# A change to a kernel

A Trainium2 kernel in raw Bass. Each change is traced through the code before it is run; then its result is given, and at the end why.

## The inputs

From the reference program:

~~~python
D_MODEL = 1024
BATCH = 1
SEQ = 512
DEPTH = 2
DEC_BATCH = 8
DEC_SEQ = 1
PAST_LEN = 1024
PAGE_SIZE = 128
HEAD_DIM = 64
D_MIX = D_MODEL
SB_HEADS = D_MIX // (4 * HEAD_DIM)
RET_HEADS = D_MIX // (4 * HEAD_DIM)
NSA_HEADS = D_MIX // (2 * HEAD_DIM)
NSA_KV = NSA_HEADS // 4
NSA_REP = NSA_HEADS // NSA_KV
D_SB = SB_HEADS * HEAD_DIM
D_RET = RET_HEADS * HEAD_DIM
D_NSA = NSA_HEADS * HEAD_DIM
D_NSA_KV = NSA_KV * HEAD_DIM
D_FF = 4 * D_MODEL
ROPE_THETA = 500000.0
ROT_DIM = HEAD_DIM // 4
RET_THETA = 10000.0
RET_CHUNK = 128
Q_BLOCK = 128
BLK_CMP = 32
BLK_SEL = 64
TOP_N = 16
WINDOW = 512
FORCE_SCORE = 1.0e4
NEG = -1.0e30
EPS = 1e-6
kernel_name = 'hymba_style_sb_retention_nsa_decoder_step'
~~~

The reference program's inputs, by name, type and shape:

~~~text
x_prompt: float32 [1, 512, 1024]
x_sample: float32 [8, 1, 1024]
cache_sb_k: float32 [2, 80, 128, 4, 64]
cache_sb_v: float32 [2, 80, 128, 4, 64]
cache_cmp_k: float32 [2, 80, 128, 2, 64]
cache_cmp_v: float32 [2, 80, 128, 2, 64]
cache_slc_k: float32 [2, 80, 128, 2, 64]
cache_slc_v: float32 [2, 80, 128, 2, 64]
state_win_k: float32 [2, 8, 512, 2, 64]
state_win_v: float32 [2, 8, 512, 2, 64]
state_ret: float32 [2, 8, 4, 64, 64]
page_table: int32 [8, 8]
norm1_g: float32 [2, 1024]
w_in: float32 [2, 1024, 3096]
nsa_q_norm: float32 [2, 64]
nsa_k_norm: float32 [2, 3, 64]
cmp_pos_k: float32 [2, 32, 64]
cmp_pos_v: float32 [2, 32, 64]
cmp_w_k: float32 [2, 64, 64]
cmp_w_v: float32 [2, 64, 64]
w_out: float32 [2, 1024, 1024]
norm2_g: float32 [2, 1024]
w_up: float32 [2, 1024, 4096]
w_down: float32 [2, 4096, 1024]
~~~

## The kernel

This version passes the check below. Parts that the changes do not touch are left out, as marked.

~~~python
import math
from contextlib import ExitStack
import numpy as np
import concourse.bass as bass
from concourse import mybir
F32 = mybir.dt.float32
BF16 = mybir.dt.bfloat16
I32 = mybir.dt.int32
ALU = mybir.AluOpType
ACT = mybir.ActivationFunctionType
AXX = mybir.AxisListType.X
P = 128
D = 1024
KD = D // P
SEQ, NB, DEPTH = 512, 8, 2
PAST, PAGE, NPAGE = 1024, 128, 8
HD = 64
TILES = SEQ // P + 1
TOK = SEQ + NB
# ... lines 20 to 22 left out
WIN = 512
N_IN = 3096
SB_Q, SB_K, SB_V = 0, 256, 512
R_Q, R_K, R_V, R_G = 768, 1024, 1280, 1536
N_Q, C_K, C_V, S_K, S_V, W_K, W_V, N_G = 1792, 2304, 2432, 2560, 2688, 2816, 2944, 3072
T_SBQ, T_SBK, T_RQ, T_RK, T_NQ, T_SK, T_WK = 0, 2, 4, 6, 8, 12, 13
PACK = {0: 0, 1: 512, 3: 896, 2: 1024}
PACKED = 1280
IT_WIN, IT_KW, IT_K, IT_VW, IT_V, IT_WO, IT_UP, IT_DN, N_ITEMS = 0, 6, 7, 15, 16, 24, 26, 34, 42
SLOTS = 3
# ... lines 33 to 60 left out
    for half, theta, cn, sn in ((32, 10000.0, "cos_r", "sin_r"), (8, 500000.0, "cos_n", "sin_n")):
# ... lines 62 to 93 left out
class Decoder:
    def __init__(self, nc, ctx, ins, outs, consts):
        self.nc, self.ctx, self.ins, self.outs, self.consts = nc, ctx, ins, outs, consts
        sb = self.sb
# ... lines 98 to 100 left out
        self.tt = sb("tt", [P, 14, TOK])
# ... lines 102 to 113 left out
        self.phi_k = sb("phi_k", [P, P])
        self.phi_v = sb("phi_v", [P, P])
        self.w_tail = sb("w_tail", [P, KD, 24])
        self.gates = sb("gates", [P, TILES, 24])
# ... lines 118 to 125 stand in the diff
        self.stat = sb("stat", [P, 75])
        self.scr = sb("scr", [P, 3200])
        self.pages = sb("pages", [P, NB], I32)
        self.row_f = sb("row_f", [P, NB])
        self.row_i = sb("row_i", [P, NB], mybir.dt.uint32)
        self.ps = ctx.enter_context(nc.psum_tensor("ps", [P, 8, 512], F32))
# ... lines 132 to 138 left out
        self.gathered = [[self.sem(f"slot{s}_{kind}_gathered") for kind in ("sb", "slc", "cmp")]
                         for s in range(SLOTS)]
# ... lines 141 to 145 left out
        self.freed = [None] * N_ITEMS
        self.issued = 0
    def sb(self, name, shape, dt=F32):
        return self.ctx.enter_context(self.nc.sbuf_tensor(name, shape, dt))
    def sem(self, name):
        s = self.ctx.enter_context(self.nc.semaphore(name))
        self.layer_sems.append(s)
        return s
    def c(self, name):
        s, w = CONST_AT[name]
        return self.cst[:, s:s + w]
# ... lines 157 to 160 left out
    def wait_item(self, eng, i, kinds=(0, 1, 2)):
        s = i % SLOTS
        if self.is_gather(i):
            n = sum(self.is_gather(j) for j in range(s, i + 1, SLOTS))
            for kind in kinds:
                eng.wait_ge(self.gathered[s][kind], 16 * n)
        else:
            eng.wait_ge(self.slot_ready[s], 16 * sum(self.loads_of(j) for j in range(s, i + 1, SLOTS)))
    def slot(self, i):
        return self.ring[:, i % SLOTS, :]
    def issue_until(self, sp, l, last):
        while self.issued < min(last, N_ITEMS):
            i = self.issued
            self.issued += 1
# ... lines 175 to 182 stand in the diff
            if i < IT_KW:
                src = a["w_in"][lay, :, i * 512:(i + 1) * 512].rearrange("o (k p) n -> p (o k) n", p=P)
                sp.dma_start(dst.rearrange("p (k n) -> p k n", k=KD), src).then_inc(ready, 16)
            elif i in (IT_KW, IT_VW):
                w = a["state_win_k" if i == IT_KW else "state_win_v"][lay]
                src = w.rearrange("o b (p j) g d -> p (o b) (j g d)", p=P)
                sp.dma_start(dst.rearrange("p (b n) -> p b n", b=NB), src).then_inc(ready, 16)
# ... lines 190 to 197 left out
            elif i < IT_DN:
                c = i - IT_UP
                src = a["w_up"][lay, :, c * 512:(c + 1) * 512].rearrange("o (k p) n -> p (o k) n", p=P)
                sp.dma_start(dst.rearrange("p (k n) -> p k n", k=KD), src).then_inc(ready, 16)
            else:
                n, q = divmod(i - IT_DN, 4)
                src = a["w_down"][lay, q * D:(q + 1) * D, n * 512:(n + 1) * 512]
# ... lines 205 to 212 stand in the diff
            src = self.ins[f"cache_{cache}_{kv}"].rearrange("l n (s i) h d -> (l n s) (i h d)", s=16)
            pool.indirect_dma_start(out=self.slot(i)[:, off:off + 8 * w], out_offset=None, in_=src,
                                    in_offset=bass.IndirectOffsetOnAxis(ap=self.row_i[:, b:b + 1], axis=0)
                                    ).then_inc(self.gathered[i % SLOTS][kind], 16)
# ... lines 217 to 239 left out
    def setup(self):
# ... lines 241 to 243 left out
        with nc.Block() as block:
# ... lines 245 to 255 left out
                sp.dma_start(self.x_res[0:NB, 4, :], a["x_sample"].rearrange("b s n -> (b s) n")).then_inc(loaded, 16)
                sp.wait_ge(loaded, 192)
# ... lines 258 to 265 stand in the diff
                dve.wait_ge(loaded, 192)
                dve.tensor_copy(self.ident_b[:], self.c("ident"))
# ... lines 268 to 290 left out
        def link(instr):
            n[0] += 1
            instr.then_inc(chain, 1)
            eng.wait_ge(chain, n[0])
# ... lines 295 to 300 left out
    def norm(self, name, gain, first=False):
# ... lines 302 to 305 left out
        squares, var_ready, root = (self.sem(name + s) for s in ("_squares", "_var", "_root"))
        scaled, turned, copied = (self.sem(name + s) for s in ("_scaled", "_turned", "_copied"))
        with nc.Block() as block:
            if first:
                @block.sync
                def _(sp):
# ... lines 312 to 335 left out
                    for kv in "kv":
                        src = a[f"state_win_{kv}"][lay, :, 1:WIN].rearrange("o b w g d -> (o b) (w g d)")
                        dst = o[f"s_win_{kv}"][lay, :, 0:WIN - 1].rearrange("o b w g d -> (o b) (w g d)")
# ... lines 339 to 381 left out
            def _(pe):
                ident = self.c("ident")
# ... lines 384 to 401 left out
    def project(self):
        nc, l, pj = self.nc, self.l, self.proj
        mm_done, out_ready = self.sem("proj_mm"), self.sem("proj_out")
        turned, t_copied = self.sem("qk_turned"), self.sem("qk_copied")
# ... lines 406 to 412 stand in the diff
        rsv = rs.rearrange("p (t h) -> p t h", t=TILES)
        tmp70 = self.scr[:, 2496:2566]
        sq = self.spare[:, 0:896].rearrange("p (h d) -> p h d", d=HD)
        e_rg = self.scr[:, 0:1280].rearrange("p (t n) -> p t n", t=TILES)
# ... lines 417 to 422 left out
        with nc.Block() as block:
# ... lines 424 to 427 left out
            def _(pe):
                ident = self.c("ident")
# ... lines 430 to 584 left out
        o, l, pj = self.outs, self.l, self.proj
        lay = bass.ds(l, 1)
        for name, c0, w in (("sb_k", SB_K, 256), ("sb_v", SB_V, 256), ("cmp_k", C_K, P), ("cmp_v", C_V, P),
                            ("slc_k", S_K, P), ("slc_v", S_V, P), ("win_k", W_K, P), ("win_v", W_V, P)):
# ... lines 589 to 596 left out
        nc, pj = self.nc, self.proj
        z_ready, abs_ready, ln_ready, l_ready = (self.sem(s) for s in ("sb_z", "sb_abs", "sb_ln", "sb_softplus"))
# ... lines 599 to 685 left out
    def retention(self):
        nc, pj, o = self.nc, self.proj, self.outs
        s_ready, copied, masked, pv_done = (self.sem(s) for s in ("ret_inner", "ret_copied", "ret_masked", "ret_pv"))
        st_mm, st_ready, var_ready, root = (self.sem(s) for s in ("ret_state_mm", "ret_state", "ret_var", "ret_root"))
# ... lines 690 to 694 left out
        with nc.Block() as block:
# ... lines 696 to 769 left out
            def _(sp):
                sp.wait_ge(st_ready, 1)
                dst = o["p_ret"][bass.ds(self.l, 1)].rearrange("o b h d e -> d (o b h) e")
# ... lines 773 to 775 left out
    def compress_prompt(self):
        nc, pj = self.nc, self.proj
        weighted, pooled, p_copied, mapped = (self.sem(s) for s in ("cp_weighted", "cp_pooled", "cp_copied",
                                                                    "cp_mapped"))
        kw = self.xt[:, 0:1024].rearrange("p (i n) -> p i n", i=8)
# ... lines 781 to 783 left out
        with nc.Block() as block:
# ... lines 785 to 798 left out
            def _(pe):
# ... lines 800 to 803 left out
                ins.then_inc(pooled, 1)
                pe.wait_ge(p_copied, 1)
                pe.matmul(self.ps[:, 1, 0:16], self.phi_k[:], pl[:, 0:16], start=True, stop=True)
                pe.matmul(self.ps[0:16, 2, 0:P], pl[:, 16:32], self.phi_v[:], start=True, stop=True
                          ).then_inc(mapped, 1)
# ... lines 809 to 816 stand in the diff
        osb = self.scr[0:32, 0:HD]
        orow = self.scr[0:NB, 128:384]
        sq = self.scr[0:NB, 384:640]
        mu, var, r, tmp = (self.small[0:NB, 4 * i:4 * i + 4] for i in range(4))
# ... lines 821 to 827 stand in the diff
                src = a["state_ret"][lay].rearrange("o b (x h) d e -> (h d) (o b) x e", h=2)
                for x in range(2):
# ... lines 830 to 836 stand in the diff
                                 src.partition_broadcast(HD)).then_inc(v_read, 16)
                with nc.allow_non_contiguous_dma("sample gates"):
                    sp.dma_start(self.gate_rows[:], s_g.rearrange("b (h c) -> (b h) c", c=3)).then_inc(v_read, 16)
                sp.wait_ge(v_read, 48)
                sp.wait_ge(st_new, 1)
                dst = o["s_ret"][lay].rearrange("o b (x h) d e -> (h d) (o b) x e", h=2)
                for x in range(2):
                    sp.dma_start(dst[:, :, x, :], st[:, :, x, :]).then_inc(self.outputs_done, 16)
                    self.n_out += 16
                sp.wait_ge(o_copied, 1)
                sp.dma_start(s_o, osb).then_inc(o_stored, 16)
                sp.wait_ge(o_stored, 16)
                sp.dma_start(orow, s_o.rearrange("(b h) d -> b (h d)", b=NB)).then_inc(o_read, 16)
                sp.wait_ge(o_read, 16)
# ... lines 851 to 863 stand in the diff
            def _(dve):
                link = self.linker(dve, "rs_dve_chain")
                dve.wait_ge(v_read, 48)
                kt = self.tt[:, T_RK:T_RK + 2, SEQ:TOK].rearrange("p x b -> p b x").unsqueeze(3).broadcast_to(
# ... lines 868 to 891 left out
            def _(act):
                act.wait_ge(var_ready, 1)
                act.activation(r, var, ACT.Ln).then_inc(root, 1)
                act.wait_ge(root, 1)
                act.activation(r, r, ACT.Exp, scale=-0.5).then_inc(root, 1)
            @block.tensor
            def _(pe):
                pe.wait_ge(built, 1)
# ... lines 900 to 906 stand in the diff
        nc, l = self.nc, self.l
# ... lines 908 to 914 left out
                        live.remove(g)
# ... lines 916 to 921 stand in the diff
                in_turn(pe, "pe")
# ... lines 923 to 932 left out
    def prompt_sparse(self):
        pj = self.proj
        qk_done, nmax_ready, exp_done, turned = (self.sem(s) for s in ("ns_qk", "ns_negmax", "ns_exp", "ns_turned"))
        copied = [self.sem("ns_copied_dve"), self.sem("ns_copied_act")]
        pv_done, o_read = self.sem("ns_pv"), self.sem("ns_o_read")
# ... lines 938 to 943 left out
        units = [(qt, br, h) for qt in range(4) for br in range(3) for h in range(8)]
        U = len(units)
# ... lines 946 to 948 left out
        def pe_steps(pe):
            for u in range(U + 2):
                if u < U:
# ... lines 952 to 962 left out
                    pe.matmul(s[:, nk - mask.shape[1]:nk], self.ident_b[:], mask, start=True, stop=True,
                              skip_group_check=True)
# ... lines 965 to 995 left out
        def copy_probs(eng, w):
# ... lines 997 to 1001 left out
            dst, src = pt[w % 2][0:k, 0:n], self.ps[0:k, 2, 0:n]
# ... lines 1003 to 1021 left out
        def dve_steps(dve):
            link = self.linker(dve, "ns_dve_chain")
            for u in range(U + 2):
# ... lines 1025 to 1033 left out
                if u >= 2 and (u - 2) % 8 == 7:
# ... lines 1035 to 1048 left out
                    if br == 0:
                        dve.tensor_tensor(acc, src, wb, ALU.mult).then_inc(o_read, 1)
                        dve.wait_ge(o_read, grp + 1)
                    else:
                        dve.tensor_tensor(ot, src, wb, ALU.mult).then_inc(o_read, 1)
                        dve.wait_ge(o_read, grp + 1)
                        link(dve.tensor_tensor(acc, acc, ot, ALU.add))
                yield
        return {"pe": pe_steps, "act": act_steps, "dve": dve_steps}
    def sample_cached(self):
        l, pj, ident = self.l, self.proj, self.c("ident")
# ... lines 1060 to 1094 stand in the diff
        p_new = scr[0:NB, 832:960]
# ... lines 1096 to 1158 stand in the diff
                      skip_group_check=True).then_inc(mapped, 1)
            yield
            q64 = self.q_nsa[:].rearrange("p b h -> p (b h)")
            pe.wait_ge(map_copied, 1)
            pe.matmul(self.ps[0:R, 6, 0:256], q64, kct, start=True, stop=True, skip_group_check=True)
            for j, blk in enumerate((T_SK, T_WK)):
                ins = pe.matmul(self.ps[0:R, 6, 256 + 8 * j:264 + 8 * j], q64, self.tt[:, blk, SEQ:TOK], start=True,
# ... lines 1166 to 1196 stand in the diff
            ins.then_inc(pt_done, 1)
            yield
# ... lines 1199 to 1210 left out
            pe.matmul(on, pj[0:NB, 4, W_V:W_V + P], p_new[:, 64:128], start=False, stop=False,
                      skip_group_check=True)
            self.wait_item(pe, IT_VW)
            w = self.slot(IT_VW)
            for b in range(NB):
                for j in range(4):
                    ins = pe.matmul(on[:, b * 8:b * 8 + 8], w[:, (b * 4 + j) * P:(b * 4 + j + 1) * P],
                                    pt_win[:, j * 64 + b * 8:j * 64 + b * 8 + 8], start=False, stop=False,
                                    skip_group_check=True)
            ins.then_inc(v_item_done, 1)
            yield
            for b in range(NB + 1):
# ... lines 1223 to 1233 stand in the diff
                                      w[:, i * 256 + x * P:i * 256 + (x + 1) * P],
# ... lines 1235 to 1244 stand in the diff
                    ins = pe.matmul(on[:, c * 8:c * 8 + 8], vc, pt_cmp[:, c * 8:c * 8 + 8], start=False,
                                    stop=(c == NB - 1), skip_group_check=True)
                    if c == NB - 1:
                        ins.then_inc(all_done, 1)
                if b < NB:
                    pe.wait_ge(v_pool_copied, b + 1)
                    pe.matmul(self.ps[0:32, 7, 0:P], plv, self.phi_v[:], start=True, stop=True,
                              skip_group_check=True).then_inc(v_mapped, 1)
                yield
        def copy_keys(eng, u):
            eng.wait_ge(turned, u + 1)
            if u >= 2:
                eng.wait_ge(scored, u - 1)
            if u % 2 == 0:
# ... lines 1259 to 1278 stand in the diff
            link(dve.tensor_tensor(masked.rearrange("p (b n) -> p b n", b=NB),
                                   self.ps[0:R, 6, 0:256].rearrange("p (b n) -> p b n", b=NB),
                                   own.unsqueeze(2).broadcast_to([R, NB, 32]), ALU.mult))
# ... lines 1282 to 1285 left out
            dve.tensor_reduce(few, masked[:, 0:16].rearrange("p (j b) -> p j b", j=2), AXX, ALU.add
                              ).then_inc(few_read, 1)
            dve.wait_ge(few_read, 1)
# ... lines 1289 to 1311 stand in the diff
            link(dve.tensor_reduce(sm(6), imp[:, 1:16], AXX, ALU.min))
            link(dve.tensor_scalar(t16[:, 1:16], imp[:, 1:16], sm(6), None, ALU.is_le))
# ... lines 1314 to 1328 stand in the diff
            link(dve.tensor_scalar(pwin, pwin, sm(10), None, ALU.mult))
            dve.wait_ge(s_exp, 1)
            link(dve.reciprocal(sm(13), sm(14)))
# ... lines 1332 to 1337 left out
            dve.tensor_copy(pt_slc, self.ps[:, 7, :]).then_inc(pt_read, 1)
            yield
            dve.wait_ge(pt_done, 2)
            dve.tensor_copy(pt_win, self.ps[:, 7, 0:256])
# ... lines 1342 to 1349 stand in the diff
            yield
        def act_steps(act):
            for u in range(U + 1):
                if u < U and u % 2 == 1:
# ... lines 1354 to 1380 stand in the diff
            for b in range(NB):
                act.wait_ge(v_pooled, b + 1)
                if b >= 1:
                    act.wait_ge(v_mapped, b)
                act.activation(plv, self.ps[:, 6, 32:64], ACT.Copy).then_inc(v_pool_copied, 1)
                act.wait_ge(v_mapped, b + 1)
# ... lines 1387 to 1400 stand in the diff
            self.gather(pool, IT_V)
            self.gather(pool, IT_V + 1)
# ... lines 1403 to 1411 stand in the diff
                                   ).then_inc(v_weighted, 1)
                if b + 2 < NB:
                    self.gather(pool, IT_V + b + 2)
                yield
        return {"pe": pe_steps, "act": act_steps, "dve": dve_steps, "pool": pool_steps}
    def output_projection(self):
        nc, l, pj = self.nc, self.l, self.proj
# ... lines 1419 to 1425 stand in the diff
            def _(sp):
                self.issue_until(sp, l, IT_UP + SLOTS)
                sp.wait_ge(self.shift_done, 32)
            @block.tensor
            def _(pe):
                ident = self.c("ident")
# ... lines 1432 to 1479 left out
            def _(dve):
                for n in range(2):
                    for t in range(TILES):
                        u, m = n * TILES + t, rows(t)
                        dve.wait_ge(mm_done, u + 1)
                        x = self.x_res[0:m, t, n * 512:(n + 1) * 512]
                        dve.tensor_tensor(x, x, self.ps[0:m, 4 + u % 4, :], ALU.add).then_inc(added, 1)
    def mlp_up(self):
        nc, l = self.nc, self.l
# ... lines 1489 to 1495 stand in the diff
            def _(sp):
                self.issue_until(sp, l, IT_DN + SLOTS)
# ... lines 1498 to 1525 left out
    def mlp_down(self):
        nc, l = self.nc, self.l
# ... lines 1528 to 1534 stand in the diff
            def _(sp):
                self.issue_until(sp, l, N_ITEMS)
            @block.tensor
            def _(pe):
                for n in range(2):
                    for q in range(4):
# ... lines 1541 to 1543 left out
                        for t in range(TILES):
# ... lines 1545 to 1547 left out
                            for k in range(8):
                                ins = pe.matmul(self.ps[0:m, bank(n, t), :], self.hid[:, q * 8 + k, cols(t)],
                                                w[:, k, :], start=(q == 0 and k == 0), stop=(q == 3 and k == 7),
                                                skip_group_check=True)
# ... lines 1552 to 1576 left out
def kernel(**inputs):
# ... lines 1578 to 1582 left out
    arrays, ins, outs = {}, {}, {}
# ... lines 1584 to 1586 left out
        ins[name] = nc.dram_tensor(f"in_{name}", a.shape, _mybir.dt.from_np(a.dtype), kind="ExternalInput").ap()
# ... lines 1588 to 1590 left out
    for name, shape in _OUTS:
        outs[name] = nc.dram_tensor(f"out_{name}", shape, F32, kind="ExternalOutput").ap()
# ... lines 1593 to 1595 left out
~~~

## The check

Each version is built for the chip and then run in the instruction-level simulator with its race detector on. The run must end, and the outputs must be finite and agree with the reference within bounds. A version can fail by a data race, a semaphore race, a deadlock, NaN or inf, wrong values, a read of memory that it has not written, or a refusal by the build. The simulator fills memory that was never written with NaN and refuses most reads of bytes that still belong to an earlier tile.

## Change 1, to the kernel above

~~~diff
--- before.py
+++ after.py
@@ -118,8 +118,7 @@
         self.pos8_k = sb("pos8_k", [P, 8, HD])
         self.pos8_v = sb("pos8_v", [P, 8, HD])
         self.q_nsa = sb("q_nsa", [P, NB, 8])
-        self.q_sb = sb("q_sb", [P, 2, NB, 2])
-        self.q_ret = sb("q_ret", [P, 544])
+        self.q_wide = sb("q_wide", [P, 544])
         self.small = sb("small", [P, 104])
         self.few = sb("few", [P, 82])
         self.gate_rows = sb("gate_rows", [NB * 8, 3])
@@ -175,8 +174,8 @@
             if self.is_gather(i):
                 continue
             if i >= SLOTS:
-                s, v = self.freed[i - SLOTS]
-                sp.wait_ge(s, v)
+                for s, v in self.freed[i - SLOTS]:
+                    sp.wait_ge(s, v)
             ready = self.slot_ready[i % SLOTS]
             dst, a = self.slot(i), self.ins
             lay = bass.ds(l, 1)
@@ -205,8 +204,8 @@
                 sp.dma_start(dst.rearrange("p (k n) -> p k n", k=KD),
                              src.rearrange("o (k p) n -> p (o k) n", p=P)).then_inc(ready, 16)
     def gather(self, pool, i):
-        s, v = self.freed[i - SLOTS]
-        pool.wait_ge(s, v)
+        for s, v in self.freed[i - SLOTS]:
+            pool.wait_ge(s, v)
         kv = "k" if i < IT_VW else "v"
         b = i - (IT_K if kv == "k" else IT_V)
         for kind, (cache, off, w) in enumerate((("sb", 0, 256), ("slc", 2048, 128), ("cmp", 3072, 128))):
@@ -258,8 +257,6 @@
             @block.vector
             def _(dve):
                 dve.memset(self.q_nsa[:], 0.0)
-                dve.memset(self.q_sb[:], 0.0)
-                dve.memset(self.q_ret[:], 0.0)
                 dve.memset(self.phi_k[:], 0.0)
                 dve.memset(self.phi_v[:], 0.0)
                 dve.memset(self.stat[:], 1.0).then_inc(zeroed, 1)
@@ -406,7 +403,7 @@
         ret_ready, q_ready, k_ready = self.sem("ret_roped"), self.sem("nsa_q_ready"), self.sem("nsa_k_ready")
         exps, var_ready, root, rs_ready = (self.sem(s) for s in ("gate_exp", "head_var", "head_root", "head_rstd"))
         for c in range(6):
-            self.freed[c] = (mm_done, TILES * (c + 1))
+            self.freed[c] = ((mm_done, TILES * (c + 1)),)
         ms = self.stat[:, 5:75]
         msv = ms.rearrange("p (t h) -> p t h", t=TILES)
         rs = self.scr[:, 2576:2646]
@@ -809,8 +806,8 @@
     def retention_sample(self):
         nc, pj, o, a, l = self.nc, self.proj, self.outs, self.ins, self.l
         lay = bass.ds(l, 1)
-        built, v_stored, v_read, st_new, o_mm, o_copied, o_stored, o_read, var_ready, root = (
-            self.sem(s) for s in ("rs_queries", "rs_v_stored", "rs_v_read", "rs_state", "rs_mm", "rs_copied",
+        cleared, built, v_stored, v_read, st_new, o_mm, o_copied, o_stored, o_read, var_ready, root = (
+            self.sem(s) for s in ("rs_cleared", "rs_queries", "rs_v_stored", "rs_v_read", "rs_state", "rs_mm", "rs_copied",
                                   "rs_o_stored", "rs_o_read", "rs_var", "rs_root"))
         st = self.xt[:, 0:1024].rearrange("p (b x e) -> p b x e", b=NB, x=2)
         vb = self.xt[:, 1024:2048].rearrange("p (b x e) -> p b x e", b=NB, x=2)
@@ -821,7 +818,7 @@
         s_v = self.nc.dram_tensor("scratch_ret_v", [NB, 256], F32, kind="Internal").ap()
         s_o = self.nc.dram_tensor("scratch_ret_o", [32, HD], F32, kind="Internal").ap()
         s_g = self.nc.dram_tensor("scratch_gates", [NB, 24], F32, kind="Internal").ap()
-        self.s_g = s_g
+        self.s_q = self.nc.dram_tensor("scratch_sb_q", [NB, 256], F32, kind="Internal").ap()
         with nc.Block() as block:
             @block.sync
             def _(sp):
@@ -830,7 +827,8 @@
                     sp.dma_start(st[:, :, x, :], src[:, :, x, :]).then_inc(self.ret_state_in, 16)
                 sp.dma_start(s_v, pj[0:NB, 4, R_V:R_V + 256]).then_inc(v_stored, 16)
                 sp.dma_start(s_g, self.gates[0:NB, 4, :]).then_inc(v_stored, 16)
-                sp.wait_ge(v_stored, 32)
+                sp.dma_start(self.s_q, pj[0:NB, 4, SB_Q:SB_Q + 256]).then_inc(v_stored, 16)
+                sp.wait_ge(v_stored, 48)
                 for h in range(2):
                     src = s_v.rearrange("b (x h e) -> h (b x) e", x=2, h=2)[h]
                     sp.dma_start(self.xt[h * HD:(h + 1) * HD, 1024:2048].rearrange("p (y e) -> p y e", e=HD),
@@ -851,13 +849,14 @@
                 sp.wait_ge(self.outputs_done, self.n_out)
             @block.gpsimd
             def _(pool):
+                pool.memset(self.q_wide[:], 0.0).then_inc(cleared, 1)
+                pool.wait_ge(cleared, 1)
                 for g in range(2):
                     p = slice(g * HD, (g + 1) * HD)
                     pool.tensor_copy(self.q_nsa[p, :, 4 * g:4 * g + 4],
                                      self.tt[p, T_NQ:T_NQ + 4, SEQ:TOK].rearrange("p r b -> p b r"))
-                    pool.tensor_copy(self.q_sb[p, :, :, g], self.tt[p, T_SBQ:T_SBQ + 2, SEQ:TOK])
                     for x in range(2):
-                        dst = self.q_ret[p, x * 256:x * 256 + 288].rearrange("p (b y) -> p b y", y=36)[:, :, 2 * x + g]
+                        dst = self.q_wide[p, x * 256:x * 256 + 288].rearrange("p (b y) -> p b y", y=36)[:, :, 2 * x + g]
                         ins = pool.tensor_copy(dst, self.tt[p, T_RQ + x, SEQ:TOK])
                 ins.then_inc(built, 1)
             @block.vector
@@ -900,7 +899,7 @@
                 pe.wait_ge(st_new, 1)
                 for b in range(NB):
                     for x in range(2):
-                        ins = pe.matmul(self.ps[0:32, 0, 0:HD], self.q_ret[:, x * 256 + b * 32:x * 256 + b * 32 + 32],
+                        ins = pe.matmul(self.ps[0:32, 0, 0:HD], self.q_wide[:, x * 256 + b * 32:x * 256 + b * 32 + 32],
                                         st[:, b, x, :], start=(b == 0 and x == 0), stop=(b == NB - 1 and x == 1))
                 ins.then_inc(o_mm, 1)
     def sparse_attention(self):
@@ -916,6 +915,8 @@
         with nc.Block() as block:
             @block.sync
             def _(sp):
+                sp.dma_start(self.q_everywhere, self.s_q.rearrange("b n -> (b n)").partition_broadcast(P)
+                             ).then_inc(self.q_spread, 16)
                 self.issue_until(sp, l, IT_WO + SLOTS)
             @block.tensor
             def _(pe):
@@ -1060,35 +1061,40 @@
         sem = self.sem
         turned, scored, item_done = sem("sk_turned"), sem("sk_scored"), sem("sk_item_done")
         copied = [sem("sk_copied_dve"), sem("sk_copied_act")]
-        weighted, pool_copied, mapped, map_copied, few_mm, few_read = (
-            sem(n) for n in ("sk_weighted", "sk_pool_copied", "sk_mapped", "sk_map_copied", "sk_few", "sk_few_read"))
-        raw_copied, back, back_copied = sem("sx_raw_copied"), sem("sx_turned_back"), sem("sx_back_copied")
+        q_cleared, q_built, win_read = sem("sk_q_cleared"), sem("sk_q_built"), sem("sk_win_read")
+        multiplied, z_read = sem("sk_multiplied"), sem("sk_z_summed")
+        self.q_spread = sem("sk_q_spread")
+        weighted, summed, pool_copied, mapped, map_copied, few_mm, few_read = (
+            sem(n) for n in ("sk_weighted", "sk_summed", "sk_pool_copied", "sk_mapped", "sk_map_copied", "sk_few",
+                             "sk_few_read"))
+        slc_read, z_ready, cum_added = sem("sx_slc_read"), sem("sx_z"), sem("sx_cum_added")
         cmax, cexp, c_norm, imp_mm = sem("sx_cmp_max"), sem("sx_cmp_exp"), sem("sx_cmp_norm"), sem("sx_importance")
         w_max, w_exp, s_max, s_exp = sem("sx_win_max"), sem("sx_win_exp"), sem("sx_slc_max"), sem("sx_slc_exp")
         abs_r, e_r, ln_r, l_r, cum_r, w_r = (sem(n) for n in ("sx_abs", "sx_e", "sx_ln", "sx_softplus", "sx_cum",
                                                               "sx_sb_w"))
         p_ready, pt_done, pt_read = sem("sx_probs"), sem("sx_pt"), sem("sx_pt_read")
-        v_weighted, v_pooled, v_pool_copied, v_mapped, v_map_copied, v_item_done, all_done = (
-            sem(n) for n in ("sv_weighted", "sv_pooled", "sv_pool_copied", "sv_mapped", "sv_map_copied",
-                             "sv_item_done", "sv_all_done"))
+        v_weighted, v_summed, v_pooled, v_pool_copied, v_mapped, v_map_copied, v_item_done, all_done = (
+            sem(n) for n in ("sv_weighted", "sv_summed", "sv_pooled", "sv_pool_copied", "sv_mapped",
+                             "sv_map_copied", "sv_item_done", "sv_all_done"))
         for i in range(IT_KW, IT_VW):
-            self.freed[i] = (item_done, i - IT_KW + 1)
+            self.freed[i] = ((item_done, i - IT_KW + 1),)
+            if i >= IT_K:
+                self.freed[i] += ((multiplied, 2 * (i - IT_K + 1)),)
         for i in range(IT_VW, IT_WO):
-            self.freed[i] = (v_item_done, i - IT_VW + 1)
+            self.freed[i] = ((v_item_done, i - IT_VW + 1),)
         scr = self.scr
         kt = [scr[:, 0:512], scr[:, 512:1024]]
         kw = scr[:, 1024:2048]
+        kw_sum = scr[:, 2048:2176]
         plk, kct = scr[:, 2048:2304], scr[:, 2304:2560]
         R = NB * 8
         xs = self.xt[:, 2560:4160]
         pslc, pwin = xs[0:R, 0:1025], xs[0:R, 1026:1539]
-        raw_slc = kt[0]
-        raw_win = kt[1][:, 0:256]
         d_slc, d_win = scr[0:R, 2944:3008], scr[0:R, 3008:3072]
         pcmp, few = self.few[0:R, 0:32], self.few[0:R, 32:34]
         imp, t16, pen = self.few[0:R, 34:50], self.few[0:R, 50:66], self.few[0:R, 66:82]
         masked = scr[0:R, 2048:2304]
-        lsb, esb = scr[:, 2304:2560], scr[:, 2560:2816]
+        z, lsb, esb = scr[:, 2560:2816], scr[:, 2304:2560], scr[:, 0:256]
         pt_slc = scr[:, 0:512]
         pt_win = scr[:, 512:768]
         pt_cmp = scr[0:32, 768:832]
@@ -1096,63 +1102,57 @@
         w_sb = scr[:, 2048:2304]
         plv = scr[:, 2816:2848]
         vc = scr[0:32, 2304:2432]
+        vw_sum = scr[:, 2432:2560]
         sm = lambda i: self.small[0:R, 40 + i:41 + i]
         gt = self.gate_rows
-        z_sb = self.ps[:, 5, 0:256]
+        cum = self.ps[:, 5, 0:256]
         on = self.ps[:, 4, 0:64]
         self.o_nsa, self.o_sb = scr[:, 960:1024], scr[:, 2848:2912]
+        unused = self.tt[:, 0:8, :].rearrange("p j t -> p (j t)")
+        prod = [unused[:, 0:1024], unused[:, 1024:2048]]
+        self.q_everywhere = unused[:, 2048:4096]
+        q_slc = self.q_wide[:, 0:512].rearrange("p (b n) -> p b n", b=NB)
         units = []
         for b in range(NB):
             s = self.slot(IT_KW)
-            units.append((IT_KW, [s[:, (b * 4 + j) * P:(b * 4 + j + 1) * P] for j in range(4)],
-                          [(5, 256 + (j * NB + b) * 8) for j in range(4)], self.q_nsa[:, b, :], b == NB - 1, None))
+            units.append((IT_KW, [s[:, (b * 4 + j) * P:(b * 4 + j + 1) * P] for j in range(4)], 6, b, b == NB - 1,
+                          None))
         for b in range(NB):
             s = self.slot(IT_K + b)
             for half in range(2):
-                for x in range(2):
-                    units.append((IT_K + b, [s[:, i * 256 + x * P:i * 256 + (x + 1) * P]
-                                             for i in range(4 * half, 4 * half + 4)],
-                                  [(5, i * 32 + b * 4 + 2 * x) for i in range(4 * half, 4 * half + 4)],
-                                  self.q_sb[:, x, b, :], False, None))
-            for half in range(2):
                 units.append((IT_K + b, [s[:, 2048 + i * P:2048 + (i + 1) * P]
-                                         for i in range(4 * half, 4 * half + 4)],
-                              [(4, (i * NB + b) * 8) for i in range(4 * half, 4 * half + 4)],
-                              self.q_nsa[:, b, :], False, b if half == 1 else None))
+                                         for i in range(4 * half, 4 * half + 4)], 4 + half, b, False,
+                              b if half == 1 else None))
         U = len(units)
         def key_copied(u):
             return copied[u % 2], u // 2 + 1
         def pe_steps(pe):
-            zero_row = self.c("neg_later")[0:1]
-            pe.matmul(self.ps[:, 5, :], zero_row, zero_row.unsqueeze(1).broadcast_to([1, 4, P]), start=True,
-                      stop=True, skip_group_check=True)
             for u in range(U + 1):
                 if u < U:
-                    item, pieces, _, _, last_read, _ = units[u]
-                    self.wait_item(pe, item, (0, 1))
+                    item, pieces = units[u][:2]
+                    self.wait_item(pe, item, (1,))
                     if u >= 1:
                         pe.wait_ge(*key_copied(u - 1))
                     for j, piece in enumerate(pieces):
                         ins = pe.transpose(self.ps[:, 7, j * P:(j + 1) * P], piece, ident)
                     ins.then_inc(turned, 1)
+                if u == 1:
+                    pe.wait_ge(q_built, 1)
                 if u >= 1:
                     w = u - 1
-                    _, _, places, q, last_read, pool_b = units[w]
+                    _, _, bank, b, last_read, pool_b = units[w]
                     pe.wait_ge(*key_copied(w))
-                    for j, (bank, c0) in enumerate(places):
-                        ins = pe.matmul(self.ps[:, bank, c0:c0 + q.shape[1]], kt[w % 2][:, j * P:(j + 1) * P], q,
-                                        start=(bank == 4), stop=True, skip_group_check=True)
-                    ins.then_inc(scored, 1)
+                    pe.matmul(self.ps[0:R, bank, :], q_slc[:, b, :], kt[w % 2], start=(b == 0), stop=(b == NB - 1),
+                              skip_group_check=True).then_inc(scored, 1)
                     if last_read:
-                        pe.matmul(self.ps[:, 6, 0:8], ident, self.q_nsa[:, 0, :], start=True, stop=True,
+                        pe.matmul(self.ps[:, 4, 0:8], ident, self.q_nsa[:, 0, :], start=True, stop=True,
                                   skip_group_check=True).then_inc(item_done, 1)
                     if pool_b is not None:
-                        pe.wait_ge(weighted, pool_b + 1)
-                        for i in range(8):
-                            ins = pe.matmul(self.ps[:, 6, pool_b * 32:(pool_b + 1) * 32], kw[:, i * P:(i + 1) * P],
-                                            self.c("blk_ind32"), start=(i == 0), stop=(i == 7),
-                                            skip_group_check=True)
-                        ins.then_inc(item_done, 1)
+                        if pool_b == 0:
+                            pe.wait_ge(win_read, 1)
+                        pe.wait_ge(summed, pool_b + 1)
+                        pe.matmul(self.ps[:, 6, pool_b * 32:(pool_b + 1) * 32], kw_sum, self.c("blk_ind32"),
+                                  start=True, stop=True, skip_group_check=True).then_inc(item_done, 1)
                 yield
             pe.wait_ge(pool_copied, 1)
             pe.matmul(self.ps[:, 6, 256:512], self.phi_k[:], plk, start=True, stop=True,
@@ -1166,31 +1166,23 @@
                                 stop=True, skip_group_check=True)
             ins.then_inc(few_mm, 1)
             yield
-            for part in range(3):
-                pe.wait_ge(raw_copied, 1 if part < 2 else 2)
-                if part >= 1:
-                    pe.wait_ge(back_copied, part)
-                src = raw_slc[:, part * 256:(part + 1) * 256] if part < 2 else raw_win
-                for j in range(4):
-                    ins = pe.transpose(self.ps[0:R, 7, j * P:(j + 1) * P], src[:, j * R:(j + 1) * R], ident)
-                ins.then_inc(back, 1)
-                yield
+            yield
             pe.wait_ge(c_norm, 1)
             pe.wait_ge(few_read, 1)
             pe.matmul(self.ps[0:R, 6, 0:16], self.c("grp")[0:R], imp, start=True, stop=True,
                       skip_group_check=True).then_inc(imp_mm, 1)
             yield
             pe.wait_ge(l_r, 1)
-            for i in range(8):
+            pe.wait_ge(slc_read, 1)
+            for i in range(7, -1, -1):
                 row = lsb[:, i * 32:(i + 1) * 32].unsqueeze(1)
-                ins = pe.matmul(z_sb[:, 0:(i + 1) * 32], self.c("neg_suffix"), row.broadcast_to([P, i + 1, 32]),
-                                start=False, stop=True, skip_group_check=True)
+                ins = pe.matmul(cum[:, 0:(i + 1) * 32], self.c("neg_suffix"), row.broadcast_to([P, i + 1, 32]),
+                                start=(i == 7), stop=True, skip_group_check=True)
                 if i < 7:
-                    ins = pe.matmul(z_sb[:, (i + 1) * 32:256], self.c("neg_later"), row.broadcast_to([P, 7 - i, 32]),
+                    ins = pe.matmul(cum[:, (i + 1) * 32:256], self.c("neg_later"), row.broadcast_to([P, 7 - i, 32]),
                                     start=False, stop=True, skip_group_check=True)
             ins.then_inc(cum_r, 1)
             yield
-            pe.wait_ge(back_copied, 3)
             pe.wait_ge(p_ready, 1)
             for i in range(8):
                 ins = pe.transpose(self.ps[:, 7, i * R:(i + 1) * R], pslc[:, i * P:(i + 1) * P], ident[0:R, 0:R])
@@ -1223,11 +1215,6 @@
                 if b < NB:
                     self.wait_item(pe, IT_V + b)
                     w = self.slot(IT_V + b)
-                    pe.wait_ge(v_weighted, b + 1)
-                    for i in range(8):
-                        ins = pe.matmul(self.ps[:, 6, 32:64], kw[:, i * P:(i + 1) * P], self.c("blk_ind32"),
-                                        start=(i == 0), stop=(i == 7), skip_group_check=True)
-                    ins.then_inc(v_pooled, 1)
                     for x in range(2):
                         for i in range(8):
                             pe.matmul(self.ps[:, 5, x * 32 + b * 4:x * 32 + b * 4 + 4],
@@ -1235,10 +1222,14 @@
                                       w_sb[:, i * 32 + b * 4:i * 32 + b * 4 + 4], start=(i == 0), stop=(i == 7),
                                       skip_group_check=True)
                     for i in range(8):
-                        ins = pe.matmul(on[:, b * 8:b * 8 + 8], w[:, 2048 + i * P:2048 + (i + 1) * P],
-                                        pt_slc[:, i * 64 + b * 8:i * 64 + b * 8 + 8], start=False, stop=False,
-                                        skip_group_check=True)
-                    ins.then_inc(v_item_done, 1)
+                        pe.matmul(on[:, b * 8:b * 8 + 8], w[:, 2048 + i * P:2048 + (i + 1) * P],
+                                  pt_slc[:, i * 64 + b * 8:i * 64 + b * 8 + 8], start=False, stop=False,
+                                  skip_group_check=True)
+                    pe.wait_ge(v_summed, b + 1)
+                    pe.matmul(self.ps[:, 6, 32:64], vw_sum, self.c("blk_ind32"), start=True, stop=True,
+                              skip_group_check=True).then_inc(v_pooled, 1)
+                    pe.matmul(self.ps[:, 6, 64:72], ident, self.q_nsa[:, 0, :], start=True, stop=True,
+                              skip_group_check=True).then_inc(v_item_done, 1)
                 if b >= 1:
                     c = b - 1
                     pe.wait_ge(v_map_copied, c + 1)
@@ -1259,20 +1250,40 @@
                 eng.tensor_copy(kt[0], self.ps[:, 7, :]).then_inc(copied[0], 1)
             else:
                 eng.activation(kt[1], self.ps[:, 7, :], ACT.Copy).then_inc(copied[1], 1)
+        def sum_products(dve, b, half):
+            dve.wait_ge(multiplied, 2 * b + half + 1)
+            dst = z.rearrange("p (i b h) -> p i b h", i=8, b=NB)[:, 4 * half:4 * half + 4, b, :]
+            dve.tensor_reduce(dst, prod[half].rearrange("p (i h d) -> p i h d", i=4, h=4), AXX, ALU.add
+                              ).then_inc(z_read, 1)
         def dve_steps(dve):
             link = self.linker(dve, "sx_dve_chain")
             for u in range(U + 1):
                 if u < U and u % 2 == 0:
                     copy_keys(dve, u)
+                if u == NB:
+                    dve.wait_ge(scored, NB)
+                    dve.tensor_copy(pwin[:, 0:512], self.ps[0:R, 6, :]).then_inc(win_read, 1)
+                b, odd = divmod(u - NB, 2)
+                if u > NB and odd == 0:
+                    sum_products(dve, b - 1, 1)
+                if u > NB and odd == 1:
+                    dve.wait_ge(weighted, b + 1)
+                    if b >= 1:
+                        dve.wait_ge(item_done, 1 + b)
+                    dve.tensor_reduce(kw_sum, kw.rearrange("p (i n) -> p n i", i=8), AXX, ALU.add
+                                      ).then_inc(summed, 1)
+                    sum_products(dve, b, 0)
                 yield
             dve.wait_ge(item_done, 1 + NB)
             dve.tensor_copy(plk, self.ps[:, 6, 0:256]).then_inc(pool_copied, 1)
+            dve.wait_ge(scored, U)
+            dve.wait_ge(z_read, 2 * NB)
+            dve.tensor_scalar(z, z, HD ** -0.5, None, ALU.mult).then_inc(z_ready, 1)
+            dve.tensor_copy(pslc[:, 0:512], self.ps[0:R, 4, :])
+            dve.tensor_copy(pslc[:, 512:1024], self.ps[0:R, 5, :]).then_inc(slc_read, 1)
             yield
             dve.wait_ge(mapped, 1)
             dve.tensor_copy(kct, self.ps[:, 6, 256:512]).then_inc(map_copied, 1)
-            dve.wait_ge(scored, U)
-            dve.tensor_copy(raw_slc, self.ps[:, 4, :]).then_inc(raw_copied, 1)
-            dve.tensor_copy(raw_win, self.ps[:, 5, 256:512]).then_inc(raw_copied, 1)
             yield
             dve.wait_ge(few_mm, 1)
             own = self.c("seq_ind")[0:R]
@@ -1289,23 +1300,18 @@
             link(dve.tensor_reduce(sm(0), pcmp, AXX, ALU.max))
             dve.tensor_scalar(sm(1), sm(0), -1.0, None, ALU.mult).then_inc(cmax, 1)
             yield
-            dve.wait_ge(back, 1)
-            dve.tensor_copy(pslc[:, 0:512], self.ps[0:R, 7, :]).then_inc(back_copied, 1)
-            yield
-            dve.wait_ge(back, 2)
-            dve.tensor_copy(pslc[:, 512:1024], self.ps[0:R, 7, :]).then_inc(back_copied, 1)
+            link(dve.tensor_copy(pwin[:, 512:513], few[:, 1:2]))
+            link(dve.tensor_reduce(sm(2), pwin, AXX, ALU.max))
+            dve.tensor_scalar(sm(3), sm(2), -1.0, None, ALU.mult).then_inc(w_max, 1)
             dve.wait_ge(cexp, 1)
             link(dve.reciprocal(sm(4), sm(5)))
             link(dve.tensor_scalar(pcmp, pcmp, sm(4), None, ALU.mult))
             dve.tensor_reduce(imp, pcmp.rearrange("p (n c) -> p n c", c=2), AXX, ALU.add).then_inc(c_norm, 1)
-            yield
-            dve.wait_ge(back, 3)
-            dve.tensor_copy(pwin[:, 0:512], self.ps[0:R, 7, :]).then_inc(back_copied, 1)
-            dve.wait_ge(back_copied, 3)
-            link(dve.tensor_copy(pwin[:, 512:513], few[:, 1:2]))
-            link(dve.tensor_reduce(sm(2), pwin, AXX, ALU.max))
-            dve.tensor_scalar(sm(3), sm(2), -1.0, None, ALU.mult).then_inc(w_max, 1)
+            dve.wait_ge(c_norm, 1)
             link(dve.tensor_scalar(pcmp, pcmp, gt[:, 0:1], None, ALU.mult))
+            dve.wait_ge(ln_r, 1)
+            dve.scalar_tensor_tensor(out=lsb, in0=z, scalar=0.0, in1=esb, op0=ALU.max, op1=ALU.add
+                                     ).then_inc(l_r, 1)
             yield
             dve.wait_ge(imp_mm, 1)
             link(dve.tensor_copy(imp, self.ps[0:R, 6, 0:16]))
@@ -1314,15 +1320,15 @@
             link(dve.tensor_tensor(t16[:, 1:16], t16[:, 1:16], self.c("blk_idx")[0:R, 1:16], ALU.mult))
             link(dve.tensor_reduce(sm(7), t16[:, 1:16], AXX, ALU.max))
             link(dve.tensor_scalar(pen, self.c("blk_idx")[0:R], sm(7), NEG, ALU.is_equal, ALU.mult))
+            dve.wait_ge(slc_read, 1)
             pv = pslc[:, 0:1024].rearrange("p (i n q) -> p i n q", i=8, n=16)
             link(dve.tensor_tensor(pv, pv, pen.unsqueeze(1).unsqueeze(3).broadcast_to([R, 8, 16, 8]), ALU.add))
             link(dve.tensor_copy(pslc[:, 1024:1025], few[:, 0:1]))
             link(dve.tensor_reduce(sm(8), pslc, AXX, ALU.max))
             dve.tensor_scalar(sm(9), sm(8), -1.0, None, ALU.mult).then_inc(s_max, 1)
-            dve.wait_ge(ln_r, 1)
-            dve.scalar_tensor_tensor(out=lsb, in0=z_sb, scalar=0.0, in1=esb, op0=ALU.max, op1=ALU.add
-                                     ).then_inc(l_r, 1)
-            yield
+            yield
+            dve.wait_ge(cum_r, 1)
+            dve.tensor_tensor(z, z, cum, ALU.add).then_inc(cum_added, 1)
             dve.wait_ge(w_exp, 1)
             link(dve.reciprocal(sm(10), sm(11)))
             link(dve.tensor_tensor(sm(10), sm(10), gt[:, 2:3], ALU.mult))
@@ -1342,8 +1348,14 @@
             dve.tensor_copy(pt_cmp, self.ps[0:32, 7, 256:256 + R])
             dve.tensor_copy(p_new, self.ps[0:NB, 7, 320:448]).then_inc(pt_read, 1)
             yield
-            for _ in range(NB + 1):
+            for b in range(NB):
+                dve.wait_ge(v_weighted, b + 1)
+                if b >= 1:
+                    dve.wait_ge(v_pooled, b)
+                dve.tensor_reduce(vw_sum, kw.rearrange("p (i n) -> p n i", i=8), AXX, ALU.add
+                                  ).then_inc(v_summed, 1)
                 yield
+            yield
             dve.wait_ge(all_done, 1)
             dve.tensor_copy(self.o_nsa, on)
             dve.tensor_copy(self.o_sb, self.ps[:, 5, 0:64])
@@ -1354,27 +1366,25 @@
                     copy_keys(act, u)
                 yield
             yield
-            act.wait_ge(raw_copied, 2)
-            act.activation(esb, z_sb, ACT.Abs).then_inc(abs_r, 1)
+            act.wait_ge(scored, U)
+            act.wait_ge(z_ready, 1)
+            act.activation(esb, z, ACT.Abs).then_inc(abs_r, 1)
             act.wait_ge(abs_r, 1)
             act.activation(esb, esb, ACT.Exp, scale=-1.0).then_inc(e_r, 1)
             yield
             act.wait_ge(e_r, 1)
-            act.wait_ge(few_mm, 1)
             act.activation(esb, esb, ACT.Ln, bias=1.0).then_inc(ln_r, 1)
             act.wait_ge(cmax, 1)
             act.activation(pcmp, pcmp, ACT.Exp, bias=sm(1), accum_out=sm(5)).then_inc(cexp, 1)
             yield
-            yield
-            yield
             act.wait_ge(w_max, 1)
             act.activation(pwin, pwin, ACT.Exp, bias=sm(3), accum_out=sm(11)).then_inc(w_exp, 1)
             yield
             act.wait_ge(s_max, 1)
             act.activation(pslc, pslc, ACT.Exp, bias=sm(9), accum_out=sm(14)).then_inc(s_exp, 1)
             yield
-            act.wait_ge(cum_r, 1)
-            act.activation(w_sb, z_sb, ACT.Exp).then_inc(w_r, 1)
+            act.wait_ge(cum_added, 1)
+            act.activation(w_sb, z, ACT.Exp).then_inc(w_r, 1)
             yield
             yield
             yield
@@ -1387,14 +1397,30 @@
                 act.activation(vc, self.ps[0:32, 7, 0:P], ACT.Copy).then_inc(v_map_copied, 1)
                 yield
         def pool_steps(pool):
+            pool.memset(self.q_wide[:], 0.0).then_inc(q_cleared, 1)
+            pool.wait_ge(q_cleared, 1)
+            for b in range(NB):
+                ins = pool.tensor_copy(q_slc[:, b, 8 * b:8 * b + 8], self.q_nsa[:, b, :])
+            ins.then_inc(q_built, 1)
             for b in range(NB):
                 self.wait_item(pool, IT_K + b, (2,))
                 if b >= 1:
-                    pool.wait_ge(item_done, 1 + b)
+                    pool.wait_ge(summed, b)
                 pool.tensor_tensor(kw.rearrange("p (i g d) -> p i g d", i=8, g=2),
                                    self.slot(IT_K + b)[:, 3072:4096].rearrange("p (i g d) -> p i g d", i=8, g=2),
                                    self.pos8_k[:].unsqueeze(2).broadcast_to([P, 8, 2, HD]), ALU.mult
                                    ).then_inc(weighted, 1)
+                self.wait_item(pool, IT_K + b, (0,))
+                if b == 0:
+                    pool.wait_ge(self.q_spread, 16)
+                for half in range(2):
+                    if b >= 1:
+                        pool.wait_ge(z_read, 2 * b - 1 + half)
+                    pool.tensor_tensor(prod[half].rearrange("p (i n) -> p i n", i=4),
+                                       self.slot(IT_K + b)[:, half * 1024:(half + 1) * 1024].rearrange(
+                                           "p (i n) -> p i n", i=4),
+                                       self.q_everywhere[:, b * 256:(b + 1) * 256].unsqueeze(1).broadcast_to(
+                                           [P, 4, 256]), ALU.mult).then_inc(multiplied, 1)
                 if b + 2 < NB:
                     self.gather(pool, IT_K + b + 2)
                 yield
@@ -1403,9 +1429,9 @@
             for b in range(NB):
                 self.wait_item(pool, IT_V + b, (2,))
                 if b == 0:
-                    pool.wait_ge(item_done, 1 + NB)
+                    pool.wait_ge(summed, NB)
                 if b >= 1:
-                    pool.wait_ge(v_pooled, b)
+                    pool.wait_ge(v_summed, b)
                 pool.tensor_tensor(kw.rearrange("p (i g d) -> p i g d", i=8, g=2),
                                    self.slot(IT_V + b)[:, 3072:4096].rearrange("p (i g d) -> p i g d", i=8, g=2),
                                    self.pos8_v[:].unsqueeze(2).broadcast_to([P, 8, 2, HD]), ALU.mult
@@ -1419,7 +1445,7 @@
         turned, t_copied, mm_done, added, s_placed = (
             self.sem(s) for s in ("op_turned", "op_copied", "op_mm", "op_added", "op_sample_placed"))
         for n in range(2):
-            self.freed[IT_WO + n] = (mm_done, TILES * (n + 1))
+            self.freed[IT_WO + n] = ((mm_done, TILES * (n + 1)),)
         src_cols = [SB_Q, SB_Q + P, R_Q, R_Q + P] + [N_Q + j * P for j in range(4)]
         with nc.Block() as block:
             @block.sync
@@ -1489,7 +1515,7 @@
         mm_done, relu_done, sq_done = (self.sem(s) for s in ("up_mm", "up_relu", "up_square"))
         H = TOK // 2
         for c in range(8):
-            self.freed[IT_UP + c] = (mm_done, 4 * (c + 1))
+            self.freed[IT_UP + c] = ((mm_done, 4 * (c + 1)),)
         rbuf = [self.scr[:, 0:TOK], self.scr[:, TOK:2 * TOK]]
         with nc.Block() as block:
             @block.sync
@@ -1528,7 +1554,7 @@
         mm_done, added = self.sem("dn_mm"), self.sem("dn_added")
         part = self.sem("dn_part")
         for i in range(8):
-            self.freed[IT_DN + i] = (part, i + 1)
+            self.freed[IT_DN + i] = ((part, i + 1),)
         bank = lambda n, t: (5 * n + t) % 8
         with nc.Block() as block:
             @block.sync
~~~

### Trace

1. The hunks, in order.
- Allocation: `q_sb` and `q_ret` become `q_wide` [128, 544]; their setup memsets go.
- `freed` entries become tuples of pairs; K items gain `(multiplied, 2*(b+1))`.
- `retention_sample`: new `cleared`, DRAM `s_q`, third store, `v_stored` wait 48, Pool memset of `q_wide`.
- `sparse_attention`: broadcast DMA `s_q` into `q_everywhere`, semaphore `q_spread`.
- `sample_cached`: new views `kw_sum` scr 2048:2176, `z` 2560:2816, `esb` 0:256, `vw_sum` 2432:2560, `prod` and `q_everywhere` in `tt` blocks 0..7, `q_slc`.
- PE: 24 units, scores into banks 6, 4, 5; dummy matmul into bank 4; single pooling matmuls; `cum` loop reversed; V loop reordered with a dummy into `ps[:, 6, 64:72]`.
- DVE: `win_read` copy, `kw_sum`, `z` and `vw_sum` reductions, `slc_read`, `cum_added`.
- ACT: reads `z`; waits change; two yields go.
- Pool: builds `q_slc`, multiplies keys by `q_everywhere`.

2. Counts. `v_stored`: three DMAs, 48, matches. `v_read` stays at two plus one, 48. `tt` blocks 0..7 hold 8×520 = 4160 columns; 4096 are used, and the sample reads of T_SK=12, T_WK=13 lie outside. Which `tt` blocks `prompt_sparse` reads is left out; the printed constants put NSA at 8 and above. `self.s_g` loses its attribute; no printed line uses it.

3. `q_wide`. In retention the memset increments `cleared`, Pool waits, then copies; the widest slice ends at 256+288 = 544. PE waits `built`. In `sample_cached` the memset, `q_cleared`, copies and `q_built` repeat the pattern, and PE waits `q_built` at u=1 before its first read. Whether blocks end in a barrier is left open here.

4. Key phase, bank 6. Units 0..7 accumulate into `ps[0:64, 6, :]`, start at b=0. DVE at u=8 waits `scored` 8, copies to `pwin`, increments `win_read`. PE's first pooling matmul into bank 6 waits `win_read`. Closed by that wait.

5. Banks 4 and 5. The dummy after w=7 writes `ps[:, 4, 0:8]`; w=8 (b=0, half 0) has start=True and rewrites rows 0:64 whole. Bank 5 starts at w=9. The pooling starts clear bits only in bank 6. The Trainium skill, "TensorE: Matmul & The Clock Gate", states that matmuls start and finish in program order, so the dummy cannot land late.

6. `kw`, `kw_sum`, `prod`. Pool b≥1 waits `summed` b before rewriting `kw`. DVE waits `weighted` b+1 and `item_done` 1+b before rewriting `kw_sum`; item_done is 1 after the window and b+1 after pooling b−1. `prod[half]` at b waits `z_read` 2b−1+half: b=1 half 0 needs 1, half 1 needs 2; b=7 half 1 needs 14. DVE's order is (b,0) at u=9+2b, (b,1) at u=10+2b, ending with (7,1) at u=24, total 16. Counts agree.

7. Deadlock? PE at u=10 waits `summed` 1, given by DVE at u=9, which needs only `weighted` 1. PE at u=10 first waits item K1, whose gather is not in the printed loop (it issues b+2). Gather K2 at the end of b=0 waits freed[6], `item_done` 1. Gather K3 at the end of b=1 waits freed[7], `item_done` 2 and `multiplied` 2, the latter Pool's own. DVE u=10 needs `turned` 11 and `multiplied` 2, both reachable. The interleaved prompt steps are left out. No cycle in the printed lines.

8. Slot release. Slot K_b is read by PE transposes (before pooling b), by Pool's cmp multiply and both sb multiplies. `multiplied` 2(b+1) covers the last two; the cmp read is covered through `weighted`, `summed`, `item_done`. Ordered.

9. `plk` over `kw_sum`: DVE waits `item_done` 9, PE's last read of `kw_sum`. `esb` at scr 0:256 over `kt[0]`: ACT waits `scored` 24, all PE reads done. The dropped `few_mm` wait guarded the old `esb` location; `lsb` over `kct` is written after DVE's own `few_mm` wait. `pt_slc` over `esb`: DVE's read of `esb` incremented `l_r`; PE waits `l_r`, then later increments `pt_done`, and the wait before the `pt_slc` copy is left out.

10. Same-engine DVE pairs. The Trainium skill, "VectorE: DVE Perf Modes", warns that a DVE read directly after a DVE write is stale without a semaphore. `z` scaling waits `z_read` 16. The `lsb` read of `z` waits `ln_r`, which follows `z_ready` through ACT. `z += cum` waits `cum_r`, after `l_r`. `pwin[:, 0:512]` is written with `win_read`; DVE does not wait on it directly, but waits `item_done` 9, which PE raised after its `win_read` wait. `pslc` gets a `slc_read` wait; the increment sits on the second copy, as `pt_read` covers three copies on its last. `pcmp` rewrite waits `c_norm`.

11. `cum` in bank 5. PE waits `slc_read`. i=7 writes 0:256 with start=True over 128 partitions, and the rest accumulate. The sum order is irrelevant. DVE reads bank 5 after `cum_r`; ACT then waits `cum_added`. PE's V matmuls into bank 5 read `w_sb` and need `w_r`; that wait is left out. `on` in bank 4 follows `slc_read` in PE's order.

12. Values. Old `z` column i*32+b*4+2x+g is head 2x+g; the new layout (i b h) matches. Was the old `tt` query pre-scaled by 0.125 while `pj` is not? The new code scales by HD^-0.5; the deciding lines are left out. Whether `pj` SB_Q sample rows still hold the query at that time is also left out. `pslc` columns: bank 4 holds i=0..3, 128 keys each, matching (i n q). Summing over i before the indicator matmul is linear and equal.

13. V loop, bank 6. PE, trip b:
`pe.matmul(self.ps[:, 6, 32:64], vw_sum, ...).then_inc(v_pooled, 1)`, then immediately
`pe.matmul(self.ps[:, 6, 64:72], ident, ...).then_inc(v_item_done, 1)`.
ACT: `act.wait_ge(v_pooled, b + 1)`, then `act.activation(plv, self.ps[:, 6, 32:64], ACT.Copy)`. At b=0 ACT waits only `v_pooled` 1. Is the dummy ordered against that read? ACT never waits `v_item_done`. PE waits `v_pool_copied` only after the dummy, at the end of the trip. For b≥1 the extra wait `v_mapped` b belongs to the previous trip. So a TensorE write and a ScalarE read touch bank 6 on all four quadrants with no order in either direction. The Trainium skill, "PSUM — Partial Sum Buffer", states that two engines on one bank and quadrant collide even at disjoint columns, raising an error and giving the reader wrong data. Before the change `v_item_done` sat on a bank 4 matmul and nothing wrote bank 6 between `v_pooled` and `v_pool_copied`. This is a new bank conflict in every trip.

14. The rest of the V loop. `vw_sum` rewrite waits `v_pooled` b; Pool waits `v_summed` b, and `summed` 8 at b=0. `vw_sum` 2432:2560 overlaps `lsb`, whose PE reads precede `pt_done`, waited by DVE. `vc` ends at 2432, disjoint.

15. Weighing. The key phase closes on printed waits, and the value questions of step 12 rest on omitted lines. The unordered pair in bank 6 exists on every schedule, from V trip 0 of the first layer, and comes before any output comparison. The forecast is a PSUM bank conflict reported as a data race.

Verdict before the run: it fails with a data race (chance of passing: 27 in 100).

### Result

The version failed with a data race.

~~~text
PsumBankConflict: PSUM bank conflict (core 0): Activation READ(ps) and the earlier PE WRITE(ps) both use PSUM bank 6, partitions 0-31, and nothing orders them: the earlier instruction is PE instruction #958 and engine Activation is only synchronized with PE instructions through #957.
Prior Instruction I-2596 :  PE Matmult out=[dt.float32@ps_set+3136:[[4096, 128], [1, 8]]] in=[dt.float32@q_nsa_set:[[64, 128], [1, 8]], dt.float32@cst_set:[[1340, 128], [1, 128]]] start_tensor_calc=True stop_tensor_calc=True tile_size=(128, 128) tile_position=(0, 0)  update:S[sv_item_done]++1
Current Instruction I-3744 : ACT Activation wait:S[sv_pooled]>=1 out=[dt.float32@scr_set+2816:[[3200, 128], [1, 32]]] in=[dt.float32@ps_set+3104:[[4096, 128], [1, 32]], 0, 1, 0] func=ActivationFunctionType.Copy  update:S[sv_pool_copied]++1
~~~

## Trying a fix

Step 13 found this fault: PE #958 is the dummy that raises `sv_item_done`, and the Activation read of bank 6 waits only `sv_pooled`, raised by #957. A repair must put both bank 6 writes before `v_pooled`; here the slot release stays after the `v_summed` wait.

~~~diff
--- before.py
+++ after.py
@@ -1227,8 +1227,8 @@
                                   skip_group_check=True)
                     pe.wait_ge(v_summed, b + 1)
+                    pe.matmul(self.ps[:, 6, 64:72], ident, self.q_nsa[:, 0, :], start=True, stop=True,
+                              skip_group_check=True).then_inc(v_item_done, 1)
                     pe.matmul(self.ps[:, 6, 32:64], vw_sum, self.c("blk_ind32"), start=True, stop=True,
                               skip_group_check=True).then_inc(v_pooled, 1)
-                    pe.matmul(self.ps[:, 6, 64:72], ident, self.q_nsa[:, 0, :], start=True, stop=True,
-                              skip_group_check=True).then_inc(v_item_done, 1)
                 if b >= 1:
                     c = b - 1
~~~

The read of trip b now follows the dummy through `v_pooled`, and the next trip's dummy follows that read through the `v_pool_copied` wait. The slot's PE reads and the `v_summed` wait still precede `v_item_done`, so no count or release moves wrongly. The remaining risk is a value fault that the stop hid: the scaling of the query in `pj`, and later reads of the `tt` blocks, rest on left-out lines. Chance of passing: 82 in 100.

The patched version passed the check.

The pass confirms that the swap closes the bank 6 pair and that the check finds no second fault behind it; the patched version was not run on a chip. It cures the fault: `v_pooled` now comes after both bank 6 writes. It gives up only that the pooling matmul no longer goes ahead of the dummy. The words "A repair must put both bank 6 writes before `v_pooled`" are too strict: a dummy in a bank that no other engine is then using, or one issued after PE's wait on `v_pool_copied`, would also remove the pair. Dropping the dummy and releasing the slot of item `IT_V + b` on `(v_pooled, b + 1)` would be another place to mend. None of these was run.

## Why change 1 failed

The deciding rule comes from the PSUM page cited in step 13: two engines need an order per bank and quadrant, even on disjoint columns. Before the change only banks 4 and 5 were written between `v_pooled` and PE's wait on `v_pool_copied`, which protected ACT's read.

By that page a chip would raise status 1004 and could give ACT wrong data whenever the two accesses overlap in time; whether they do was not run.

The trace in hindsight. The forecast was right, and step 13 decided it.

Step 9 is false in "The dropped `few_mm` wait guarded the old `esb` location". The old `esb` was scr 2560:2816, and Abs and Exp wrote it before that wait. `few_mm` follows PE's read of `kct`, 2304:2560, the bytes of `lsb`.

Steps 2, 7, 9, 11 and 12 rested partly on left-out lines. The failing run stopped at the race and left those doubts open. The patched version changes nothing they touch and passed, so `prod` in `tt`, the `HD ** -0.5` scale and the `s_q` source hold under the check.

To carry over. When a matmul is added only to carry a semaphore increment, check which PSUM bank it writes and whether every ScalarE or VectorE access to that bank in a quadrant that the matmul writes, at any columns, is ordered before or after that very matmul. An order only after the matmul before it is not enough.
